# A change to a kernel

A Trainium2 kernel in Tile. Each change is traced through the code before it is run; then its result is given, and at the end why.

## The inputs

From the reference program:

~~~python
D_MODEL = 1024
BATCH = 1
SEQ = 256
DEPTH = 2
EPS = 1e-6
D_FF = -(-8 * D_MODEL // (3 * 256)) * 256
POOL_WINDOWS = (2, 4, 8, 16)
POOL_WIDTH = D_MODEL // 2
POOL_GROUP = POOL_WIDTH // len(POOL_WINDOWS)
HGRN_HEADS = 4
HGRN_DK = 128
HGRN_DV = (D_MODEL // 2) // HGRN_HEADS
HGRN_CHUNK = 64
HGRN_KW = HGRN_HEADS * HGRN_DK
HGRN_VW = HGRN_HEADS * HGRN_DV
HYB_IN = POOL_WIDTH + 2 * HGRN_KW + 2 * HGRN_VW
HYB_OUT = POOL_WIDTH + HGRN_VW
DIL_GROUPS = ((128, 1), (512, 4), (2048, 16))
ATT_HEADS_PER_GROUP = 8
ATT_HEAD_DIM = 64
ATT_GROUP_WIDTH = ATT_HEADS_PER_GROUP * ATT_HEAD_DIM
N_ATT_HEADS = len(DIL_GROUPS) * ATT_HEADS_PER_GROUP
ATT_QKV = 3 * len(DIL_GROUPS) * ATT_GROUP_WIDTH
ATT_OUT = ATT_GROUP_WIDTH
REL_BUCKETS = 32
REL_MAX_DIST = 2048
N_HYB = (DEPTH + 1) // 2
N_ATT = DEPTH // 2
D_MIX = D_MODEL
FOX_HEADS = 8
FOX_HEAD_DIM = 64
FOX_WIDTH = FOX_HEADS * FOX_HEAD_DIM
Q_BLOCK = 128
S5_WIDTH = D_MIX - FOX_WIDTH
S5_GROUP = 16
S5_STATE = 64
def setup_inputs(seed=0):
    out = dict(first_inputs(seed))
    for name, value in second_inputs(seed + 1).items():
        if name != "x":
            out[name + "_2"] = value
    return out
def setup_inputs(seed=0):
    import zlib
    import numpy as np
    out = dict(_drawn_inputs(seed))
    spreads = {}
    factors = {'s5_a_re_2': 64.0,
     's5_a_im_2': 33.464,
     's5_log_dt_2': 41.136,
     's5_b_re_2': 40.496,
     's5_b_im_2': 38.424,
     's5_c_re_2': 51.176,
     's5_c_im_2': 43.112,
     's5_b_glu_2': 52.529,
     'mlstm_conv_b_2': 27.375,
     'mlstm_i_bias_2': 36.987,
     'moe_b_group_2': 22.079,
     'moe_b_expert_2': 26.955}
    for name, (base, spread) in spreads.items():
        noise = np.random.default_rng([zlib.crc32(name.encode()), seed]).standard_normal(out[name].shape)
        drawn = base * np.exp(spread * noise) if base else spread * noise
        out[name] = jnp.asarray(drawn.astype(out[name].dtype))
    for name, factor in factors.items():
        out[name] = (out[name] * factor).astype(out[name].dtype)
    return out
~~~

## The kernel

This version passes the check below. Parts that the changes do not touch are left out, as marked.

~~~python
import math
from contextlib import ExitStack
import numpy as np
import concourse.bass as bass
import concourse.tile as tile
from concourse import mybir
F32 = mybir.dt.float32
F32R = mybir.dt.float32r
BF = mybir.dt.bfloat16
U32 = mybir.dt.uint32
I32 = mybir.dt.int32
AF = mybir.ActivationFunctionType
# ... lines 13 to 23 left out
UNIT = 1024
# ... lines 25 to 73 left out
    P = np.zeros((128, 4, 3, 128), np.float32)
    for g, w in enumerate((2, 4, 8, 16)):
        for s0 in range(2):
# ... lines 77 to 95 left out
def pack(inputs):
    I = {k: _f32(v) for k, v in inputs.items()}
# ... lines 98 to 110 left out
        u.append(form_a(np.concatenate([a, b], axis=2).reshape(1024, 2 * D_FF)))
# ... lines 112 to 168 left out
    cw = I["mlstm_conv_w_2"][0].reshape(4, 2, 8, 128).transpose(3, 2, 1, 0)
# ... lines 170 to 190 left out
class K:
    def __init__(self, tc, a, out, ctx):
        self.tc, self.nc, self.a, self.out = tc, tc.nc, a, out
        nc = self.nc
        E = ctx.enter_context
        self.con = E(tc.tile_pool(name="con", bufs=1))
        self.rawp = E(tc.tile_pool(name="raw", bufs=6))
        self.spl = E(tc.tile_pool(name="spl", bufs=4))
        self.res = E(tc.tile_pool(name="res", bufs=1))
        self.sm = E(tc.tile_pool(name="sm", bufs=2))
        self.tmp = E(tc.tile_pool(name="tmp", bufs=2))
# ... lines 202 to 206 left out
        self.plan = []
        self.ready = []
# ... lines 209 to 212 left out
        self.ident = cm[:, 0:128]
# ... lines 214 to 220 left out
    def later(self):
        st = ExitStack()
# ... lines 223 to 225 left out
    def nm(self, s):
        self.n += 1
        return f"{s}_{self.n}"
    def raw(self, name, i):
        t = self.rawp.tile([128, UNIT], F32, tag="raw", name=self.nm("raw"))
# ... lines 231 to 247 left out
    AHEAD = 2
    def prepare(self):
        nc = self.nc
        name, i = self.plan.pop(0)
        r = self.raw(name, i)
        hi = self.spl.tile([128, UNIT], F32R, tag="whi", name=self.nm("whi"))
        lo = self.spl.tile([128, UNIT], F32R, tag="wlo", name=self.nm("wlo"))
        nc.scalar.copy(hi, r)
        e = nc.gpsimd if (name, i) in self.early else nc.vector
        e.tensor_tensor(lo, r, hi.bitcast(F32), op=ALU.subtract)
        self.ready.append(((name, i), hi, lo))
    def split(self, name, i):
        while self.plan and len(self.ready) <= self.AHEAD:
            self.prepare()
        key, hi, lo = self.ready.pop(0)
# ... lines 263 to 266 left out
    def plan_of(st):
        R = range
        if st == 0:
            return ([("hyb_fq", i) for i in R(8)] + [("hyb_uv", i) for i in R(8)] + [("hyb_g", i) for i in R(4)]
                    + [("hyb_out", i) for i in R(8)])
        if st in (1, 3):
            l = st // 2
            o = [[("ffn_in", l * 44 + 2 * j), ("ffn_in", l * 44 + 2 * j + 1), ("ffn_out", l * 22 + j - 1)] for j in R(22)]
            return o[0][:2] + sum(o[1:], []) + [("ffn_out", l * 22 + 21)]
        if st == 2:
            return [("att_v", i) for i in R(12)] + [("att_qk", i) for i in R(24)] + [("att_out", i) for i in R(4)]
        if st == 4:
            return ([("ev_u", i) for i in R(4)] + [("ev_v", i) for i in R(4)] + [("ev_qk", i) for i in R(8)]
                    + [("ev_out", i) for i in R(4)] + [("s5_glu", i) for i in R(2)]
                    + [("ev_out", i) for i in R(4, 8)])
        if st == 6:
            return ([("od_qk", i) for i in R(16)] + [("od_v", i) for i in R(8)] + [("od_o", i) for i in R(8)]
                    + [("od_out", i) for i in R(8)])
        return []
    def split_act(self, hi, lo, src, eng=None):
        nc = self.nc
        nc.scalar.copy(hi, src)
        (eng or nc.vector).tensor_tensor(lo, src, hi.bitcast(F32), op=ALU.subtract)
    def psw(self, name="pw"):
        return self.pw.tile([128, 512], F32, tag="w", name=self.nm(name))
    def pso(self, name="po"):
        return self.po.tile([128, 512], F32, tag="o", name=self.nm(name))
    def proj_b(self, act, name, u0, nk, ps):
        nc = self.nc
        hi, lo = act
        for kk in range(nk):
            wh, wl = self.split(name, u0 + kk)
            for k2 in range(2):
                k = kk * 2 + k2
                first = (k == 0)
# ... lines 302 to 308 left out
    def proj_a(self, act, name, u, o):
        nc = self.nc
        hi, lo = act
# ... lines 312 to 317 left out
    def proj_a2(self, act, name, u, ps=None):
# ... lines 319 to 332 left out
    def small_a(self, act, w, nm_):
        nc = self.nc
        hi, lo = act
        wh, wl = w
        ps = self.psw(nm_)
# ... lines 338 to 344 left out
    def act_tiles(self):
        hi = self.res.tile([128, 8, 256], F32R, tag="hTh", name=self.nm("hTh"))
        lo = self.res.tile([128, 8, 256], F32R, tag="hTl", name=self.nm("hTl"))
        return hi, lo
    def feat(self, act, t, src, r, s8):
        nc = self.nc
        hi, lo = act
# ... lines 352 to 355 left out
        for q in range(2):
# ... lines 357 to 368 left out
            ks = slice(q * 4, q * 4 + 4)
# ... lines 370 to 373 left out
    def rsqrt(self, vh):
        V = self.nc.vector
# ... lines 376 to 378 left out
        V.tensor_scalar(t.bitcast(I32), vh.bitcast(I32), 1, None, op0=ALU.logical_shift_right)
# ... lines 380 to 406 left out
    def first_norm(self, i):
        act = self.act_tiles()
        s8, ab, _ = self.mods[i]
        for t in range(2):
            r = self.rms_of(self.halves(self.x[t]))
            u = self.tmp.tile([128, D], F32, tag="big", name=self.nm("xa"), bufs=2)
# ... lines 413 to 415 left out
    def join(self, ps, i, nxt):
        nc = self.nc
        act = self.act_tiles()
        gp = self.mods[i][2]
        us, rs = [], []
        for t in range(2):
            u = self.tmp.tile([128, D], F32, tag="big", name=self.nm("pay"), bufs=2)
# ... lines 423 to 429 left out
        for t in range(2):
# ... lines 431 to 434 left out
            if nxt:
                s8, ab, _ = self.mods[i + 1]
# ... lines 437 to 458 left out
    def modulation(self, i, nbs=range(6)):
# ... lines 460 to 462 left out
        for nb in nbs:
# ... lines 464 to 483 left out
            if nb < 2:
                pt = self.psw("modt")
# ... lines 486 to 506 left out
    def ffn(self, act, l, hook=None):
        nc = self.nc
        ps = [[self.pso("fo") for n in range(2)] for t in range(2)]
        with self.tc.tile_pool(name=f"ff{l}", bufs=2) as P:
# ... lines 511 to 543 left out
    def out_proj(self, ps, yact, name, ks, nk):
        yh, yl = yact
        for k in ks:
            self.down(ps, (yh[:, k, :], yl[:, k, :]), name, k, k == 0, k == nk - 1)
    def y_tiles(self):
        yh = self.res.tile([128, 8, 256], F32R, tag="yh", name=self.nm("yh"))
        yl = self.res.tile([128, 8, 256], F32R, tag="yl", name=self.nm("yl"))
        return yh, yl
    def hybrid(self, act):
        nc, tc, a = self.nc, self.tc, self.a
        with tc.tile_pool(name="hy", bufs=1) as P:
            yact = self.y_tiles()
            yh, yl = yact
            M = P.tile([128, 9, 128], F32R, name="hM")
            for i0, i1 in ((0, 8), (8, 9)):
                Mr = self.rawp.tile([128, i1 - i0, 128], F32, tag="raw", name=self.nm("raw"))
# ... lines 560 to 590 left out
            for u in range(2):
# ... lines 592 to 602 left out
                for h in range(2):
                    c = slice(h * 256, h * 256 + 256)
                    hd = u * 2 + h
# ... lines 606 to 614 left out
                for t in range(2):
                    pt = self.psw("hlt")
# ... lines 617 to 627 left out
            def levels(t, g, hp):
# ... lines 629 to 631 left out
                for hh in range(2):
                    h = 2 * hp + hh
                    hs = slice(h * 128, (h + 1) * 128)
# ... lines 635 to 695 left out
            for g in range(4):
                gs = slice(g * 128, (g + 1) * 128)
# ... lines 698 to 715 left out
            for t in range(2):
                po = self.psw("ho")
                for h in range(4):
                    hs = slice(h * 128, (h + 1) * 128)
# ... lines 720 to 726 left out
                for h in range(4):
                    hs = slice(h * 128, (h + 1) * 128)
                    nc.scalar.activation(sq[:, hs], po[:, hs], AF.Square, accum_out=ssq[:, t, h:h + 1])
                r = self.rstd_of(ssq[:, t, :], 1.0 / 128, EPS)
                pt = self.psw("hot")
                for h in range(4):
                    hs = slice(h * 128, (h + 1) * 128)
# ... lines 734 to 752 left out
        ps = self.psw("arb")
# ... lines 754 to 758 left out
    def dilated(self, act):
        nc, tc, a = self.nc, self.tc, self.a
        with tc.tile_pool(name="at", bufs=1) as P:
            yact = self.y_tiles()
            yh, yl = yact
# ... lines 764 to 782 left out
            for pr in range(4):
# ... lines 784 to 794 left out
                for hh in range(2):
                    slot = pr * 2 + hh
                    PT = P.tile([128, 2, 3, 256], F32, tag="apt", name=self.nm("apt"), bufs=2)
                    for t in range(2):
# ... lines 799 to 829 left out
                        for s in range(t + 1):
                            pt = self.psw("apt")
# ... lines 832 to 844 left out
    def ln_setup(self, i):
        nc = self.nc
        gr = self.res.tile([128, D], F32, tag="gp", name=self.nm("lngr"), bufs=2)
        br = self.res.tile([128, D], F32, tag="gp", name=self.nm("lnbr"), bufs=2)
        nc.sync.dma_start(out=gr, in_=self.a["ln_g"][i:i + 1, :].to_broadcast([128, D]))
        nc.sync.dma_start(out=br, in_=self.a["ln_b"][i:i + 1, :].to_broadcast([128, D]))
        b8 = self.sm.tile([8, 128], F32, tag="s8", name=self.nm("lnb8"))
        nc.sync.dma_start(out=b8, in_=self.a["ln_b"][i].rearrange("(k n) -> k n", k=8))
        return gr, br, b8
    def ln(self, ps, cols_, last=False):
        nc = self.nc
        gr, br, b8 = cols_
        V = nc.vector
# ... lines 858 to 860 left out
            z = self.tmp.tile([128, D], F32, tag="big", name=self.nm("lnz"), bufs=2)
# ... lines 862 to 886 left out
    def s5_tables(self, P):
# ... lines 888 to 891 left out
        are, aim = pr[:, 0], pr[:, 1]
# ... lines 893 to 926 left out
        v.tensor_tensor(den, are, are, op=ALU.mult)
# ... lines 928 to 940 left out
        for q in range(4):
            js = slice(q * 4, q * 4 + 4)
            E = P.tile([128, 4, 2, 256], F32, tag="s5E", name=self.nm("s5E"), bufs=2)
# ... lines 944 to 967 left out
    def s5_maps(self, P):
# ... lines 969 to 971 left out
        c0 = self.rawp.tile([128, 2, 16, 32], F32, tag="raw", name=self.nm("raw"))
# ... lines 973 to 985 left out
    def even(self, act):
        nc, tc, a = self.nc, self.tc, self.a
        with tc.tile_pool(name="ev", bufs=1) as P:
            yact = self.y_tiles()
            yh, yl = yact
# ... lines 991 to 1012 left out
            def state_space(jj):
                bt = self.rawp.tile([128, 4, 2, 128], F32, tag="raw", name=self.nm("raw"))
# ... lines 1015 to 1017 left out
                    tb = self.rawp.tile([128, 2, 2, 256], F32, tag="raw", name=self.nm("raw"))
# ... lines 1019 to 1021 left out
                for q in range(4):
                    j = jj * 4 + q
                    cb = tabs[q // 2][:, q % 2, 0:1, :].to_broadcast([128, 2, 256])
                    sb = tabs[q // 2][:, q % 2, 1:2, :].to_broadcast([128, 2, 256])
# ... lines 1026 to 1036 left out
                    mg = self.s5m[:, j:j + 1].to_broadcast([128, 256])
                    for i in range(2):
                        nc.vector.tensor_tensor_scan(h[:, i, :], mg, m1[:, i, :], 0.0, ALU.mult, ALU.add)
                    oc = P.tile([128, 2, 256], F32, tag="eoc", name=self.nm("eoc"), bufs=4)
                    os_ = P.tile([128, 2, 256], F32, tag="eos", name=self.nm("eos"), bufs=4)
                    nc.gpsimd.tensor_tensor(oc, h, cb, op=ALU.mult)
                    nc.gpsimd.tensor_tensor(os_, h, sb, op=ALU.mult)
                    outs.append((j, oc, os_))
                py = self.psw("ey")
                terms = ((0, 0, 0), (0, 1, 2), (1, 0, 2), (1, 1, 1))
                for ti, (w, i, ci) in enumerate(terms):
                    for q, (j, oc, os_) in enumerate(outs):
                        nc.tensor.matmul(py[32 * q:32 * q + 32, 0:256], s5c[:, ci, j, :], (oc, os_)[w][:, i, :],
# ... lines 1050 to 1056 left out
            def fox(pr):
# ... lines 1058 to 1064 left out
                for hh in range(2):
                    hd = pr * 2 + hh
                    PT = P.tile([128, 2, 256], F32, tag="ept", name=self.nm("ept"), bufs=2)
                    PTs.append(PT)
                    sel = self.ident[0:8, hd:hd + 1].to_broadcast([8, 128])
                    ps = self.pso("es")
                    pt = self.pso("ept")
                    for t in range(2):
# ... lines 1073 to 1088 left out
                        for s in range(t + 1):
                            nc.tensor.transpose(pt[:, (t + s) * 128:(t + s + 1) * 128], sc[:, s * 128:(s + 1) * 128], self.ident)
                        nc.scalar.copy(PT[:, 0:t + 1, ts], pt[:, t * 128:t * 128 + W].rearrange("p (s t) -> p s t", t=128))
                po = self.pso("eo")
                for hh in range(2):
                    hd = pr * 2 + hh
                    o = po[hh * 64:hh * 64 + 64, 0:256]
                    vs = slice(hd * 64, hd * 64 + 64)
                    nc.tensor.matmul(o, v[:, 0, vs], PTs[hh][:, 0, :], start=True, stop=False)
                    nc.tensor.matmul(o[:, 128:256], v[:, 1, vs], PTs[hh][:, 1, 128:256], start=False, stop=True)
                nc.scalar.copy(yh[:, pr, :], po[:, 0:256])
                nc.vector.tensor_tensor(yl[:, pr, :], po[:, 0:256], yh[:, pr, :].bitcast(F32), op=ALU.subtract)
# ... lines 1101 to 1103 left out
            for t in range(2):
                nc.scalar.copy(v[:, t, :], pv[t])
# ... lines 1106 to 1112 left out
            self.split_act(yh[:, 4:8, :], yl[:, 4:8, :], yg)
            wl = [self.split("s5_glu", kk) for kk in range(2)]
            pgs = [self.psw("eg") for _ in range(2)]
            for n in range(4):
                o = pgs[n // 2][:, (n % 2) * 256:(n % 2) * 256 + 256]
                for k in range(4):
                    wh, wlo = wl[k // 2]
                    c2 = slice(k % 2 * 512 + n * 128, k % 2 * 512 + n * 128 + 128)
                    nc.tensor.matmul(o, wh[:, c2], yh[:, 4 + k, :], start=(k == 0), stop=False)
                    nc.tensor.matmul(o, wh[:, c2], yl[:, 4 + k, :], start=False, stop=False)
                    nc.tensor.matmul(o, wlo[:, c2], yh[:, 4 + k, :], start=False, stop=(k == 3))
            for n in range(4):
# ... lines 1125 to 1128 left out
                self.split_act(yh[:, 4 + n, :], yl[:, 4 + n, :], yg[:, n, :])
            self.out_proj(acc, yact, "ev_out", range(4, 8), 8)
            return acc
    def logsig_tok(self, fT, c0, fb, lf, P, pre):
        nc = self.nc
        n = lf.shape[-1]
        pt = self.psw("lst")
        for t in range(2):
            nc.tensor.transpose(pt[:, t * 32:(t + 1) * 32], fT[:, t * 128:(t + 1) * 128], self.ident[0:32, 0:32])
        z = P.tile([128, 2, n], F32, name=pre + "lsz")
        src = pt[:, 0:64].rearrange("p (t h) -> p t h", t=2)
        nc.vector.tensor_tensor(z, src[:, :, c0:c0 + n], fb[:, None, :].to_broadcast([128, 2, n]), op=ALU.add)
# ... lines 1141 to 1145 left out
        return pt
    def mlstm(self, act):
        nc, tc, a = self.nc, self.tc, self.a
        with tc.tile_pool(name="ml", bufs=1) as P:
            yact = self.y_tiles()
            yh, yl = yact
            pf = self.small_a(act, self.small_w("od_if"), "mf")
            fT = P.tile([32, 256], F32, name="mfT")
            nc.scalar.copy(fT, pf)
            bb = P.tile([128, 16], F32, name="mbb")
            nc.sync.dma_start(out=bb, in_=a["od_bias"][0:1, :].to_broadcast([128, 16]))
            lf = P.tile([128, 2, 8], F32, name="mlf")
            pt = self.logsig_tok(fT, 8, bb[:, 8:16], lf, P, "m")
            li = P.tile([128, 2, 8], F32, name="mli")
            nc.vector.tensor_tensor(li, pt[:, 0:64].rearrange("p (t h) -> p t h", t=2)[:, :, 0:8],
                                    bb[:, None, 0:8].to_broadcast([128, 2, 8]), op=ALU.add)
# ... lines 1162 to 1164 left out
            nc.tensor.matmul(pc[:8, 256:384], li[:, 0, :], self.ident, start=True, stop=True)
            nc.tensor.matmul(pc[:8, 384:512], li[:, 1, :], self.ident, start=True, stop=True)
# ... lines 1167 to 1174 left out
            for i in range(2):
                for t in range(2):
                    nc.tensor.transpose(pm[:, (i * 2 + t) * 8:(i * 2 + t) * 8 + 8], cm[:, i, t * 128:(t + 1) * 128],
                                        self.ident[0:8, 0:8])
# ... lines 1179 to 1185 left out
            for hd in range(8):
                p = self.proj_a2(act, "od_qk", hd * 2, self.pso("mqk"))
                qk = P.tile([128, 2, 256], F32, tag="mqk", name=self.nm("mqk"), bufs=2)
                for i in range(2):
                    z = p[:, i * 256:(i + 1) * 256]
                    nc.scalar.activation(qk[:, i, :], z, AF.Identity, bias=cv[:, hd, i, 4:5], scale=cv[:, hd, i, 3:4])
                    for tap in (2, 1, 0):
                        d = 3 - tap
                        nc.vector.scalar_tensor_tensor(qk[:, i, d:256], z[:, 0:256 - d], cv[:, hd, i, tap:tap + 1],
                                                       qk[:, i, d:256], op0=ALU.mult, op1=ALU.add)
                nc.scalar.activation(qs[:, hd], qk, AF.Silu)
            PT = P.tile([128, 8, 2, 256], F32, name="mPT")
            def scores(hd):
                sel = self.ident[0:8, hd:hd + 1].to_broadcast([8, 128])
                pg = self.psw("mg")
                ps = self.psw("ms")
                pt = self.psw("mpt")
                for t in range(2):
# ... lines 1204 to 1209 left out
                    nc.scalar.activation(dm, dm, AF.Exp, bias=ncm[:, t, hd:hd + 1])
                    nc.tensor.matmul(ps[:, cs], qs[:, hd, 0, ts], qs[:, hd, 1, 0:W], start=True, stop=True)
# ... lines 1212 to 1216 left out
                    nc.vector.tensor_tensor(dn, dn, emt[:, t, hd:hd + 1], op=ALU.max)
# ... lines 1218 to 1220 left out
                    for s in range(t + 1):
                        nc.tensor.transpose(pt[:, (t + s) * 128:(t + s + 1) * 128], dm[:, s * 128:(s + 1) * 128], self.ident)
                    nc.scalar.copy(PT[:, hd, 0:t + 1, ts], pt[:, cs].rearrange("p (s t) -> p s t", t=128))
            v = P.tile([128, 2, 1024], F32, name="mv")
            for n in range(2):
# ... lines 1226 to 1229 left out
                for t in range(2):
                    nc.scalar.copy(v[:, t, n * 512:(n + 1) * 512], pv[t])
            for u in range(4):
# ... lines 1233 to 1236 left out
                for hh in range(2):
                    hd = 2 * u + hh
                    vs = slice(hd * 128, hd * 128 + 128)
                    o = po[:, hh * 256:hh * 256 + 256]
                    nc.tensor.matmul(o, v[:, 0, vs], PT[:, hd, 0, :], start=True, stop=False)
                    nc.tensor.matmul(o[:, 128:256], v[:, 1, vs], PT[:, hd, 1, 128:256], start=False, stop=True)
                y = P.tile([128, 2, 256], F32, tag="myo", name=self.nm("myo"), bufs=2)
                nc.vector.tensor_tensor(y, po.rearrange("p (c t) -> p c t", c=2), so, op=ALU.mult)
                self.split_act(yh[:, 2 * u:2 * u + 2, :], yl[:, 2 * u:2 * u + 2, :], y)
# ... lines 1246 to 1248 left out
    def gating(self, act, gw, gb, P):
# ... lines 1250 to 1253 left out
        nc.scalar.copy(gT, pg)
        pt = self.psw("gt")
        for t in range(2):
            nc.tensor.transpose(pt[:, t * 32:(t + 1) * 32], gT[:, t * 128:(t + 1) * 128], self.ident[0:32, 0:32])
        lg = P.tile([128, 2, 20], F32, name="glg")
        v.tensor_tensor(lg, pt[:, 0:64].rearrange("p (t h) -> p t h", t=2)[:, :, 0:20],
                        gb[:, None, :].to_broadcast([128, 2, 20]), op=ALU.add)
        k = [0]
        def T(shape):
            k[0] += 1
            return P.tile(shape, F32, name=f"gs{k[0]}")
        def first_of(eq):
            c = T([128, 2, 4])
# ... lines 1267 to 1269 left out
            o = T([128, 2, 4])
            v.scalar_tensor_tensor(o, c, 1.0, eq, op0=ALU.is_equal, op1=ALU.mult)
# ... lines 1272 to 1274 left out
        m = T([128, 2, 1])
        v.tensor_reduce(m, g, axis=AX.X, op=ALU.max)
        d = T(B4)
        v.tensor_tensor(d, g, m.to_broadcast(B4), op=ALU.subtract)
        eq = T(B4)
        v.tensor_scalar(eq, d, 0.0, None, op0=ALU.is_equal)
        ohg = first_of(eq)
        e = T(B4)
        nc.scalar.activation(e, d, AF.Exp)
        s = T([128, 2, 1])
        v.tensor_reduce(s, e, axis=AX.X, op=ALU.add)
        gval = T([128, 2, 1])
        v.reciprocal(gval, s)
        pr = T([128, 2, 4, 4])
        ea = lg[:, :, 4:20].rearrange("p t (g j) -> p t g j", g=4)
        for t in range(2):
            v.tensor_tensor(pr[:, t], ea[:, t], ohg[:, t, :, None].to_broadcast([128, 4, 4]), op=ALU.mult)
        sel = T(B4)
        for t in range(2):
            v.tensor_reduce(sel[:, t, :], pr[:, t].rearrange("p g j -> p j g"), axis=AX.X, op=ALU.add)
        m2 = T([128, 2, 1])
        v.tensor_reduce(m2, sel, axis=AX.X, op=ALU.max)
        v.tensor_tensor(sel, sel, m2.to_broadcast(B4), op=ALU.subtract)
        ex = T(B4)
        nc.scalar.activation(ex, sel, AF.Exp)
        sx = T([128, 2, 1])
        v.tensor_reduce(sx, ex, axis=AX.X, op=ALU.add)
        v.reciprocal(sx, sx)
        v.tensor_tensor(ex, ex, sx.to_broadcast(B4), op=ALU.mult)
        v1 = T([128, 2, 1])
        v.tensor_reduce(v1, ex, axis=AX.X, op=ALU.max)
        eq1 = T(B4)
        v.tensor_tensor(eq1, ex, v1.to_broadcast(B4), op=ALU.is_equal)
        oh1 = first_of(eq1)
        ex2 = T(B4)
        v.scalar_tensor_tensor(ex2, oh1, -2.0, ex, op0=ALU.mult, op1=ALU.add)
        v2 = T([128, 2, 1])
        v.tensor_reduce(v2, ex2, axis=AX.X, op=ALU.max)
        eq2 = T(B4)
        v.tensor_tensor(eq2, ex2, v2.to_broadcast(B4), op=ALU.is_equal)
        oh2 = first_of(eq2)
        sv = T([128, 2, 1])
        v.tensor_tensor(sv, v1, v2, op=ALU.add)
        v.reciprocal(sv, sv)
        v.tensor_tensor(sv, sv, gval, op=ALU.mult)
        oh12 = T(B4)
        v.tensor_tensor(oh12, oh1, oh2, op=ALU.add)
        mask = P.tile([128, 2, 4, 4], BF, name="gmask")
        for t in range(2):
            v.tensor_tensor(mask[:, t], ohg[:, t, :, None].to_broadcast([128, 4, 4]),
                            oh12[:, t, None, :].to_broadcast([128, 4, 4]), op=ALU.mult)
        v.tensor_tensor(oh1, oh1, v1.to_broadcast(B4), op=ALU.mult)
        v.tensor_tensor(oh2, oh2, v2.to_broadcast(B4), op=ALU.mult)
        v.tensor_tensor(oh1, oh1, oh2, op=ALU.add)
        v.tensor_tensor(oh1, oh1, sv.to_broadcast(B4), op=ALU.mult)
        comb = T([128, 2, 4, 4])
        for t in range(2):
            v.tensor_tensor(comb[:, t], ohg[:, t, :, None].to_broadcast([128, 4, 4]),
# ... lines 1333 to 1339 stand in the diff
        acc = self.acc_tiles()
        with tc.tile_pool(name=f"moe{l}", bufs=1) as P:
            order = []
# ... lines 1343 to 1363 stand in the diff
                k, t = fifo.pop(0)
                assert k == (e, i), (k, e, i)
                return t
            y0, y1 = self.y_tiles()
            xh = y0.rearrange("p k t -> p (k t)").rearrange("p (t d) -> p t d", t=2)
            xl = y1.rearrange("p k t -> p (k t)").rearrange("p (t d) -> p t d", t=2)
            for t in range(2):
                nc.scalar.copy(xh[:, t, :], self.x[t])
                V.tensor_tensor(xl[:, t, :], self.x[t], xh[:, t, :].bitcast(F32), op=ALU.subtract)
            io = P.tile([128, 64], F32, name="io")
            nc.sync.dma_start(out=io, in_=a["c_iota"])
            gw = self.small_w("moe_gw", l)
            gb = P.tile([128, 20], F32, name="ggb")
            nc.sync.dma_start(out=gb, in_=a["moe_gb"][l:l + 1, :].to_broadcast([128, 20]))
            fetch(len(ring))
            tri = P.tile([128, 256], BF, name="tri")
            nc.gpsimd.tensor_copy(tri, self.triu)
            one = P.tile([128, 128], BF, name="oneb")
            nc.gpsimd.memset(one, 1.0)
            comb, mask = self.gating(act, gw, gb, P)
            pr = self.psw("rk")
            nc.tensor.matmul(pr[:, 0:16], tri[:, 0:128], mask[:, 0, :], start=True, stop=True)
            nc.tensor.matmul(pr[:, 16:32], tri[:, 128:256], mask[:, 0, :], start=True, stop=False)
            nc.tensor.matmul(pr[:, 16:32], tri[:, 0:128], mask[:, 1, :], start=False, stop=True)
            for t in range(2):
# ... lines 1389 to 1404 stand in the diff
                V.scalar_tensor_tensor(rem, pr[:, 32:48], c, rem, op0=ALU.is_gt, op1=ALU.add)
            totf = P.tile([128, 1], F32, name="totf")
            V.tensor_reduce(totf, rem, axis=AX.X, op=ALU.add)
# ... lines 1408 to 1432 stand in the diff
                cw = P.tile([128, 1], F32, tag="cw", name=self.nm("cw"), bufs=3)
                oT = P.tile([128, 256], F32R, tag="oT", name=self.nm("oT"), bufs=2)
                V.tensor_scalar(oT, pt[:, 0:256], 0.0, None, op0=ALU.not_equal)
# ... lines 1436 to 1455 stand in the diff
                    V.scalar_tensor_tensor(yl[:, c], y[n], cw, yh[:, c].bitcast(F32), op0=ALU.mult, op1=ALU.subtract)
                return yh, yl
            def scatter(oT, ys, first, last):
                yh, yl = ys
                for t in range(2):
                    for n in range(2):
                        c = slice(n * 512, n * 512 + 512)
# ... lines 1463 to 1502 stand in the diff
                    return P.tile(shape, dt, tag=f"v{k[0]}", name=self.nm("v"))
                has = T([128, 16])
                V.tensor_scalar(has, rem, 0.0, None, op0=ALU.is_gt)
                cs = T([128, 16])
                V.tensor_tensor_scan(cs, self.ones[:, 0:16], has, 0.0, ALU.mult, ALU.add)
                sel = T([128, 16])
                V.scalar_tensor_tensor(sel, cs, 1.0, has, op0=ALU.is_equal, op1=ALU.mult)
# ... lines 1510 to 1522 stand in the diff
                V.scalar_tensor_tensor(sc, sel, 1.0, rem, op0=ALU.mult, op1=ALU.mult, accum_out=r1)
                pb = T([128, 2])
                cb = T([128, 2])
                for t in range(2):
                    V.scalar_tensor_tensor(sc, sel, 1.0, pos[:, t, :], op0=ALU.mult, op1=ALU.mult,
                                           accum_out=pb[:, t:t + 1])
                    V.scalar_tensor_tensor(sc, sel, 1.0, comb[:, t, :], op0=ALU.mult, op1=ALU.mult,
                                           accum_out=cb[:, t:t + 1])
                V.scalar_tensor_tensor(pb, r1.to_broadcast([128, 2]), -64.0, pb, op0=ALU.mult, op1=ALU.add)
                V.tensor_tensor(rem, rem, sel, op=ALU.subtract)
                oh = T([128, 2, 2, 64], F32R)
                oc = T([128, 2, 2, 64])
                for t in range(2):
                    V.tensor_tensor(oh[:, t], io[:, None, :].to_broadcast([128, 2, 64]),
                                    pb[:, t:t + 1, None].to_broadcast([128, 2, 64]), op=ALU.is_equal)
                    V.tensor_scalar(oc[:, t], oh[:, t].bitcast(F32), cb[:, t:t + 1], None, op0=ALU.mult)
                xg = T([128, 1024])
                for n in range(2):
                    ps = self.psw("xg")
                    c = slice(n * 512, n * 512 + 512)
                    for t in range(2):
                        o = oh[:, t].rearrange("p h s -> p (h s)")
                        nc.tensor.matmul(ps, o, xh[:, t, c], start=(t == 0), stop=False)
# ... lines 1546 to 1558 stand in the diff
                        k_ = i * 2 + k2
                        for h in range(2):
# ... lines 1561 to 1577 stand in the diff
        return acc
    def run(self, lo=0, hi=8):
        nc, tc = self.nc, self.tc
        act = None
        self.plan = [u for st in range(lo, min(hi, 5)) for u in self.plan_of(st)]
        self.early = {u for st in range(lo + 1, 7) for u in self.plan_of(st)[:3]}
        if lo == 6:
            self.plan = self.plan_of(6)
        self.hi = hi
        def hook(P):
            self.s5_tables(P)
            self.att_bias(P)
        if lo < 4:
            self.mod_setup()
            for _ in self.modulation(lo, (0, 1, 2, 3)):
                pass
            self.bg.append(self.modulation(lo, (4, 5)))
        if 1 < lo < 5:
            with tc.tile_pool(name="s5t", bufs=2) as P:
                hook(P)
        for st in range(lo, hi):
            if st < 4:
                if st == lo and st < 3 and st + 1 < hi:
                    self.bg.append(self.modulation(st + 1))
                self.every = self.EVERY[st]
                if act is None:
                    act = self.first_norm(st)
                if st == 0:
                    ps = self.hybrid(act)
                elif st == 2:
                    ps = self.dilated(act)
                else:
                    ps = self.ffn(act, st // 2, hook if st == 1 else None)
                self.drain()
                if st < 2 and st + 2 < hi:
                    self.bg.append(self.modulation(st + 2))
                act = self.join(ps, st, st < 3 and st + 1 < hi)
# ... lines 1615 to 1627 stand in the diff
                nc.sync.dma_start(out=self.out[t * 128:(t + 1) * 128, :], in_=self.x[t])
    def raw_feat(self):
        nc = self.nc
        act = self.act_tiles()
        for t in range(2):
            self.feat(act, t, self.x[t], None, None)
        return act
def build(tc, aps, out, lo=0, hi=8):
    with ExitStack() as ctx:
        k = K(tc, aps, out, ctx)
        k.dram = ctx.enter_context(tc.tile_pool(name="dr", bufs=1, space=DRAM))
        k.run(lo, hi)
def kernel(**inputs):
    import concourse.bacc as bacc
# ... lines 1642 to 1644 left out
    aps = {n: nc.dram_tensor(f"in_{n}", v.shape, mybir.dt.from_np(v.dtype), kind="ExternalInput").ap()
           for n, v in arrays.items()}
    out = nc.dram_tensor("out_0", (S, D), F32, kind="ExternalOutput").ap()
# ... lines 1648 to 1651 left out
~~~

## The check

Each version is built for the chip and then run in the instruction-level simulator with its race detector on. The run must end, and the outputs must be finite and agree with the reference within bounds. A version can fail by a data race, a semaphore race, a deadlock, NaN or inf, wrong values, a read of memory that it has not written, or a refusal by the build. The simulator fills memory that was never written with NaN and refuses most reads of bytes that still belong to an earlier tile. Tile gives a tile its slot at its first write; tiles of one tag take their slots in the order in which the code first writes them, while other ready work may be reordered; a deadlock over slots is found when the kernel is built.

## Change 1, to the kernel above

~~~diff
--- before.py
+++ after.py
@@ -1333,7 +1333,13 @@
                             oh1[:, t, None, :].to_broadcast([128, 4, 4]), op=ALU.mult)
         return comb.rearrange("p t g j -> p t (g j)"), mask.rearrange("p t g j -> p t (g j)")
     CAP = 64
-    MW = 4
+    MW = 8
+    def gate_up(self, G, xT, s0, w, i, c0, c1):
+        for k2 in range(2):
+            k = i * 2 + k2
+            for h in range(2):
+                self.nc.tensor.matmul(G[64 * h:64 * h + 64, :], xT[:, k, s0 + 64 * h:s0 + 64 * h + 64],
+                                      w[h][:, k2 * 512 + c0:k2 * 512 + c1], start=(k == 0), stop=(k == 7))
     def moe(self, act, l):
         nc, tc, a = self.nc, self.tc, self.a
         V = nc.vector
@@ -1343,21 +1349,24 @@
             for p in range(8):
                 for i in (0, 1, 2, 3, 4, 5):
                     order += [(2 * p, i), (2 * p + 1, i)]
-            ring = ["whi", "raw", "wlo", "raw", "mw"] * 4 + ["raw"] * 6
-            ring = ["whi", "wlo", "raw"] * 4 + ["raw"] * 2 + ["mw"] * self.MW
-            pools = {"whi": self.spl, "wlo": self.spl, "raw": self.rawp, "mw": P}
+            ring = ["ab"] + ["mw"] * self.MW + ["whi", "wlo", "raw"] * 4 + ["raw", "big", "gp"] * 2
+            pools = {"whi": self.spl, "wlo": self.spl, "raw": self.rawp, "mw": P, "ab": self.res, "gp": self.res,
+                     "big": self.tmp}
+            bufs = {"mw": self.MW, "gp": 2}
             fifo = []
             nf = [0]
             def tile_of(kind):
-                kw = {"bufs": self.MW} if kind == "mw" else {}
+                kw = {"bufs": bufs[kind]} if kind in bufs else {}
                 return pools[kind].tile([128, UNIT], F32, tag=kind, name=self.nm("mw"), **kw)
+            def place():
+                nf[0] += 1
+                return tile_of(ring[(nf[0] - 1) % len(ring)])
             def fetch(n=1):
                 for _ in range(n):
                     if not order:
                         return
                     e, i = order.pop(0)
-                    t = tile_of(ring[nf[0] % len(ring)])
-                    nf[0] += 1
+                    t = place()
                     nc.sync.dma_start(out=t, in_=a["moe_w"][l * 16 + e, i])
                     fifo.append(((e, i), t))
             def get(e, i):
@@ -1389,16 +1398,6 @@
                 nc.tensor.matmul(pr[:, 32:48], one, mask[:, t, :], start=(t == 0), stop=(t == 1))
             pos = P.tile([128, 2, 16], F32, name="pos")
             V.tensor_tensor(pos, pr[:, 0:32].rearrange("p (t e) -> p t e", t=2), mask, op=ALU.mult)
-            OH = P.tile([128, 2, 1024], F32R, name="OH")
-            OC = P.tile([128, 2, 1024], F32, name="OC")
-            for g in range(4):
-                gs = slice(g * 256, g * 256 + 256)
-                for t in range(2):
-                    o = OH[:, t, gs].rearrange("p (e s) -> p e s", e=4)
-                    V.tensor_tensor(o, io[:, None, :].to_broadcast([128, 4, 64]),
-                                    pos[:, t, g * 4:g * 4 + 4, None].to_broadcast([128, 4, 64]), op=ALU.is_equal)
-                    nc.gpsimd.tensor_tensor(OC[:, t, gs].rearrange("p (e s) -> p e s", e=4), o.bitcast(F32),
-                                            comb[:, t, g * 4:g * 4 + 4, None].to_broadcast([128, 4, 64]), op=ALU.mult)
             rem = P.tile([128, 16], F32, name="rem")
             V.tensor_scalar(rem, pr[:, 32:48], 64.0, None, op0=ALU.is_gt)
             for c in (128.0, 192.0):
@@ -1408,25 +1407,32 @@
             tot = P.tile([128, 1], I32, name="tot")
             V.tensor_copy(tot, totf)
             def gather(g):
+                OH = P.tile([128, 2, 256], F32R, tag="OH", name=self.nm("OH"), bufs=2)
+                OC = P.tile([128, 2, 256], F32, tag="OC", name=self.nm("OC"), bufs=2)
+                for t in range(2):
+                    o = OH[:, t, :].rearrange("p (e s) -> p e s", e=4)
+                    V.tensor_tensor(o, io[:, None, :].to_broadcast([128, 4, 64]),
+                                    pos[:, t, g * 4:g * 4 + 4, None].to_broadcast([128, 4, 64]), op=ALU.is_equal)
+                    nc.gpsimd.tensor_tensor(OC[:, t, :].rearrange("p (e s) -> p e s", e=4), o.bitcast(F32),
+                                            comb[:, t, g * 4:g * 4 + 4, None].to_broadcast([128, 4, 64]), op=ALU.mult)
                 tag = ("hTh", "hTl")[g % 2]
                 xT = self.res.tile([128, 8, 256], F32, tag=tag, name=self.nm("xT"))
-                gs = slice(g * 256, g * 256 + 256)
                 for q in range(4):
                     ps = self.psw("xg")
                     for kk in range(2):
                         ks = slice((q * 2 + kk) * 128, (q * 2 + kk) * 128 + 128)
                         o = ps[:, kk * 256:kk * 256 + 256]
                         for t in range(2):
-                            nc.tensor.matmul(o, xh[:, t, ks], OH[:, t, gs], start=(t == 0), stop=False)
-                            nc.tensor.matmul(o, xl[:, t, ks], OH[:, t, gs], start=False, stop=(t == 1))
+                            nc.tensor.matmul(o, xh[:, t, ks], OH[:, t, :], start=(t == 0), stop=False)
+                            nc.tensor.matmul(o, xl[:, t, ks], OH[:, t, :], start=False, stop=(t == 1))
                     evac(xT[:, q * 2:q * 2 + 2, :], ps.rearrange("p (k t) -> p k t", k=2), q)
-                return xT
+                return xT, OC
             def evac(dst, v, q):
                 if q % 2:
                     V.tensor_copy(dst, v)
                 else:
                     nc.scalar.copy(dst, v)
-            def back(oc, S_):
+            def back(oc):
                 pt = self.psw("oT")
                 for t in range(2):
                     nc.tensor.transpose(pt[:, t * 128:(t + 1) * 128], oc[t], self.ident)
@@ -1436,20 +1442,18 @@
                 V.tensor_reduce(cw, pt[:, 0:256], axis=AX.X, op=ALU.add)
                 return oT, cw
             def hidden(G):
-                n = G.shape[1]
-                s = P.tile([128, 2, 128], F32, tag="hs", name=self.nm("hs"), bufs=2)
-                nc.scalar.activation(s[:, 0:n, :], G[:, :, 0, :], AF.Silu)
-                h = P.tile([128, 2, 128], F32, tag="hd", name=self.nm("hd"), bufs=2)
-                V.tensor_tensor(h[:, 0:n, :], s[:, 0:n, :], G[:, :, 1, :], op=ALU.mult)
+                s = P.tile([128, 128], F32, tag="hs", name=self.nm("hs"), bufs=2)
+                nc.scalar.activation(s, G[:, 0, :], AF.Silu)
+                h = P.tile([128, 128], F32, tag="hd", name=self.nm("hd"), bufs=2)
+                V.tensor_tensor(h, s, G[:, 1, :], op=ALU.mult)
                 pt = self.psw("hT")
-                for f in range(n):
-                    nc.tensor.transpose(pt[:, f * 128:(f + 1) * 128], h[:, f, :], self.ident)
-                hT = P.tile([128, 2, 128], F32, tag="hT", name=self.nm("hT"), bufs=2)
-                nc.scalar.copy(hT[:, 0:n, :], pt[:, 0:n * 128].rearrange("p (f s) -> p f s", f=n))
+                nc.tensor.transpose(pt[:, 0:128], h, self.ident)
+                hT = P.tile([128, 128], F32, tag="hT", name=self.nm("hT"), bufs=2)
+                nc.scalar.copy(hT, pt[:, 0:128])
                 return hT
             def scaled(y, cw):
-                yh = P.tile([128, 1024], F32R, tag="yh", name=self.nm("yh"), bufs=2)
-                yl = P.tile([128, 1024], F32R, tag="yl", name=self.nm("yl"), bufs=2)
+                yh = P.tile([128, 1024], F32R, tag="yh", name=self.nm("yh"), bufs=1)
+                yl = P.tile([128, 1024], F32R, tag="yl", name=self.nm("yl"), bufs=1)
                 for n in range(2):
                     c = slice(n * 512, n * 512 + 512)
                     nc.scalar.activation(yh[:, c], y[n], AF.Copy, scale=cw)
@@ -1463,40 +1467,7 @@
                         ts = slice(t * 128, t * 128 + 128)
                         nc.tensor.matmul(acc[t][n], oT[:, ts], yh[:, c], start=first, stop=False, skip_group_check=True)
                         nc.tensor.matmul(acc[t][n], oT[:, ts], yl[:, c], start=False, stop=last, skip_group_check=True)
-            xT = gather(0)
-            late = None
-            for p in range(8):
-                G = self.psw("mg")
-                for i in range(4):
-                    w = [get(2 * p + h, i) for h in range(2)]
-                    for k2 in range(2):
-                        k = i * 2 + k2
-                        for h in range(2):
-                            s0 = (p % 2) * 128 + 64 * h
-                            nc.tensor.matmul(G[64 * h:64 * h + 64, :], xT[:, k, s0:s0 + 64],
-                                             w[h][:, k2 * 512:(k2 + 1) * 512], start=(k == 0), stop=(k == 7))
-                    fetch(2)
-                if late is not None:
-                    scatter(*late)
-                oT, cw = back([OC[:, t, p * 128:(p + 1) * 128] for t in range(2)], 128)
-                hT = hidden(G.rearrange("p (f h c) -> p f h c", f=2, h=2))
-                if p % 2 == 1 and p < 7:
-                    xT = gather(p // 2 + 1)
-                y = [self.psw("my") for n in range(2)]
-                for f in range(2):
-                    w = [get(2 * p + h, 4 + f) for h in range(2)]
-                    for n in range(2):
-                        for h in range(2):
-                            nc.tensor.matmul(y[n][64 * h:64 * h + 64, :], hT[:, f, 64 * h:64 * h + 64],
-                                             w[h][:, n * 512:(n + 1) * 512], start=(f == 0), stop=(f == 1))
-                    fetch(2)
-                late = (oT, scaled(y, cw), p == 0, p == 7)
-            scatter(*late)
-            if l == 0 and self.hi > 6:
-                self.plan = self.plan_of(6)
-                while len(self.ready) <= self.AHEAD:
-                    self.prepare()
-            def block(b):
+            def front(b):
                 k = [0]
                 def T(shape, dt=F32):
                     k[0] += 1
@@ -1510,13 +1481,13 @@
                 sc = T([128, 16])
                 ef = T([128, 1])
                 V.scalar_tensor_tensor(sc, sel, 1.0, io[:, 0:16], op0=ALU.mult, op1=ALU.mult, accum_out=ef)
-                V.tensor_scalar(ef, ef, float(l * 16 - 1), None, op0=ALU.add)
+                V.tensor_scalar(ef, ef, float(l * 16 - 1), float(l * 16), op0=ALU.add, op1=ALU.max)
                 ei = T([128, 1], I32)
                 V.tensor_copy(ei, ef)
                 e = nc.values_load(ei[0:1, 0:1], engines=[mybir.EngineType.SP], min_val=l * 16, max_val=l * 16 + 15)
                 w = []
                 for i in range(6):
-                    t = tile_of("raw")
+                    t = place() if b == 0 else tile_of("mw")
                     nc.sync.dma_start(out=t, in_=a["moe_w"][bass.ds(e, 1), i].rearrange("o p n -> (o p) n"))
                     w.append(t)
                 r1 = T([128, 1])
@@ -1546,13 +1517,14 @@
                         nc.tensor.matmul(ps, o, xl[:, t, c], start=False, stop=(t == 1))
                     nc.scalar.copy(xg[:, c], ps)
                 xb = T([128, 8, 128])
-                for q in range(4):
+                for q in range(2):
                     ps = self.psw("xt")
-                    for kk in range(2):
-                        k_ = q * 2 + kk
+                    for kk in range(4):
+                        k_ = q * 4 + kk
                         nc.tensor.transpose(ps[:, kk * 128:kk * 128 + 128], xg[:, k_ * 128:(k_ + 1) * 128], self.ident)
-                    evac(xb[:, q * 2:q * 2 + 2, :], ps[:, 0:256].rearrange("p (k t) -> p k t", k=2), q)
-                oT, cw = back([oc[:, t].rearrange("p h s -> p (h s)") for t in range(2)], 128)
+                    evac(xb[:, q * 4:q * 4 + 4, :], ps.rearrange("p (k t) -> p k t", k=4), q)
+                return w, xb, back([oc[:, t].rearrange("p h s -> p (h s)") for t in range(2)])
+            def rest(w, xb, oT, cw):
                 G = self.psw("mg")
                 for i in range(4):
                     for k2 in range(2):
@@ -1561,17 +1533,64 @@
                             c0 = k2 * 512 + h * 256
                             nc.tensor.matmul(G[64 * h:64 * h + 64, 0:256], xb[:, k_, 64 * h:64 * h + 64],
                                              w[i][:, c0:c0 + 256], start=(k_ == 0), stop=(k_ == 7))
-                hT = hidden(G[:, 0:256].rearrange("p (f h c) -> p f h c", f=1, h=2))
+                hT = hidden(G[:, 0:256].rearrange("p (h c) -> p h c", h=2))
                 y = [self.psw("my") for n in range(2)]
                 for n in range(2):
                     for h in range(2):
-                        nc.tensor.matmul(y[n][64 * h:64 * h + 64, :], hT[:, 0, 64 * h:64 * h + 64],
+                        nc.tensor.matmul(y[n][64 * h:64 * h + 64, :], hT[:, 64 * h:64 * h + 64],
                                          w[4 + h][:, n * 512:(n + 1) * 512], start=True, stop=True)
                 scatter(oT, scaled(y, cw), False, True)
+            xT, OC = gather(0)
+            late = None
+            for p in range(8):
+                s0 = (p % 2) * 128
+                parts = ((0, 512),) if p < 7 else ((0, 256), (256, 512))
+                ws = None
+                Gs = []
+                for c0, c1 in parts:
+                    G = self.psw("mg")[:, 0:c1 - c0]
+                    if ws is None:
+                        ws = []
+                        for i in range(4):
+                            ws.append([get(2 * p + h, i) for h in range(2)])
+                            if p == 7:
+                                continue
+                            self.gate_up(G, xT, s0, ws[i], i, c0, c1)
+                            fetch(2)
+                    if p == 7:
+                        for i in range(4):
+                            self.gate_up(G, xT, s0, ws[i], i, c0, c1)
+                    Gs.append(G)
+                if late is not None:
+                    scatter(*late)
+                oT, cw = back([OC[:, t, s0:s0 + 128] for t in range(2)])
+                hT = []
+                for G in Gs:
+                    v = G.rearrange("p (f h c) -> p f h c", h=2, c=128)
+                    hT += [hidden(v[:, f]) for f in range(v.shape[1])]
+                if p % 2 == 1 and p < 7:
+                    xT, OC = gather(p // 2 + 1)
+                y = [self.psw("my") for n in range(2)]
+                for f in range(2):
+                    w = [get(2 * p + h, 4 + f) for h in range(2)]
+                    for n in range(2):
+                        for h in range(2):
+                            nc.tensor.matmul(y[n][64 * h:64 * h + 64, :], hT[f][:, 64 * h:64 * h + 64],
+                                             w[h][:, n * 512:(n + 1) * 512], start=(f == 0), stop=(f == 1))
+                    fetch(2)
+                late = (oT, scaled(y, cw), p == 0, p == 7)
+                if p == 6:
+                    first = front(0)
+            scatter(*late)
+            if l == 0 and self.hi > 6:
+                self.plan = self.plan_of(6)
+                while len(self.ready) <= self.AHEAD:
+                    self.prepare()
             n = nc.values_load(tot[0:1, 0:1], min_val=0, max_val=7)
             def more(b):
                 with tc.If(n > b):
-                    block(b)
+                    w, xb, (oT, cw) = first if b == 0 else front(b)
+                    rest(w, xb, oT, cw)
                     if b < 6:
                         more(b + 1)
             more(0)
@@ -1615,13 +1634,12 @@
             else:
                 if act is None:
                     act = self.raw_feat()
-                c = self.ln_setup(st - 4)
-                if st == 4:
-                    ps = self.even(act)
-                elif st == 6:
-                    ps = self.mlstm(act)
+                if st % 2:
+                    ps = self.moe(act, (st - 5) // 2)
+                    c = self.ln_setup(st - 4)
                 else:
-                    ps = self.moe(act, (st - 5) // 2)
+                    c = self.ln_setup(st - 4)
+                    ps = self.even(act) if st == 4 else self.mlstm(act)
                 act = self.ln(ps, c, last=(st == 7))
         if hi < 8:
             for t in range(2):
~~~

### Trace

1. Hunks in order.
- `MW` 4 to 8; new `gate_up` with a column range.
- New `ring`: `["ab"] + ["mw"]*8 + ["whi","wlo","raw"]*4 + ["raw","big","gp"]*2`; new `pools`, `bufs`, `place`.
- The whole-size `OH`/`OC` are removed; `gather(g)` builds [128,2,256] ones, two bufs, and returns `OC`.
- `back` loses an argument. `hidden` handles one 128-wide slice. `yh`/`yl` go from 2 bufs to 1.
- `block(b)` is split into `front(b)` (routing, weight DMA, gather, `back`) and `rest`. `ef` gains `max`. Weights come from `place()` for b=0 and from `mw` afterwards. `xb` is evacuated in two banks.
- The main loop is rewritten: p=7 uses two 256-column passes, and `front(0)` runs after p=6.
- `ln_setup` moves behind `moe` for odd stages.

2. Ring arithmetic. The length is 1+8+12+6 = 27. Per ring: whi 4, wlo 4, raw 4+2 = 6, mw 8, big 2, gp 2, ab 1. The pools give spl 4, raw 6, tmp 2, res 1; `bufs` gives mw 8 and gp 2. So the tile displaced by placement k is always k-27, for every tag. `fetch(len(ring))` fills 0..26. At p=0, after `gate_up` for i=0 (tiles 0 and 1), `fetch(2)` places 27 (ab, displacing 0) and 28 (mw, displacing 1). Both have had their last reader written. Each p consumes 12 and fetches 12, so this holds throughout. There are 96 orders; 27+60 = 87 are placed after p=4, and p=5 places the remaining nine, 87..95, displacing 60..68, the first nine tiles of p=5, each after its use. Order is empty from then on. No slot cycle arises here.

3. p=7 takes all eight gate/up tiles before any matmul and does not fetch. Could it starve? Its tiles are 84..95, all placed during p=5 (84..86 during p=4). `get` asserts the order (2p+h, i), and the loop asks i=0..3 with h=0,1, matching `order`. It closes.

4. Columns at p=7: `w[h][:, k2*512+c0:k2*512+c1]` with (0,256) and (256,512). The original split is `(f h c)` with h=2, c=128, so f=0 is columns 0:256. Each G is 256 wide, v has one f, and `hT` ends with two entries in order f=0, f=1. For p<7, G is 512 wide and v has two. `hT[f]` feeds `get(..., 4+f)`, as before. The halves G[0:64] and G[64:128] lie in separate quadrants, so each `start` clears only its own bits; the Trainium skill's PSUM page states that the clear covers one bank by the quadrants written. Two Gs come from two `psw` calls, hence separate banks.

5. PSUM rotation: the buffer count of `pw` is left out. Written order at p=7 is G, G, oT, hT, hT, y, y. Each G is last read by its `hidden` before y is written, and the oT bank is read inside `back`. Peak simultaneous need is small: two Gs plus one.

6. OH/OC. `gather(0)` serves p=0,1; `gather(p//2+1)` runs after p=1,3,5, after that p's `back`. `back` reads `OC[:, t, s0:s0+128]` with s0=(p%2)*128, equal to the old global p*128 within group p//2. One-hot equality uses pos columns g*4..g*4+3, as before. GpSimd writes OC in SBUF from SBUF, which is legal.

7. oT has bufs=2. Order around the end: oT(6), oT(front 0), oT(7). Does oT(7) need a slot held until `rest`? It displaces oT(6), whose reader is `scatter(*late)` at p=7, written before `back`. front's oT keeps its own slot until `rest`. In `front(1)` the next oT takes either slot after `scatter`/`rest(0)`. cw has 3 and is freed in `scaled`. With one `yh`, `scaled` at p is written after `scatter` of p-1. `hT` has two bufs and two per p; both are read by y before the next p writes. No cycle.

8. `front(0)` is now unconditional, so n=0 must be harmless. With rem all 0, has and sel are 0, ef = 0 + (l*16-1), and `op1=ALU.max` lifts it to l*16, within `min_val`. pb becomes 0, cb 0, outputs finite and unused. For a real overflow, ef-1+l*16 is at least l*16, so the max changes nothing. `rem` is decremented once before `front(1)`; `tot` was formed from the original rem earlier. Tags v1.. have one buffer; xb of `front(0)` is read in `rest(0)`, written before `front(1)` writes again.

9. Which slots does `front(0)` take? nf=96, and 96 mod 27 = 15: whi, wlo, raw, whi, wlo, raw, displacing 69..74, which belong to p=5 and p=6 and are used. w[0] and w[3] sit in whi, w[1] and w[4] in wlo, and are read by `rest` inside `tc.If(n > 0)`. In between, for l=0, `while len(self.ready) <= self.AHEAD` calls `prepare`. If the plan is spent after stage 4, it runs three times: three whi, three wlo, three raw. The whi slots hold 90, 93 (p=7, released) and 96, 99 (front). So hi#1 and hi#2 fit, but hi#3 must wait for w[0], released only after the If. Is that a deadlock?

10. Following hi#3: its copy waits for the release of w[0]; that release needs `rest(0)` in the If unit. What does the If unit need? `tot`, w, xb, oT, PSUM tag w, and the mw tiles of `front(1..)`. None of them is hi#3, and nothing in the If writes whi, wlo or raw. raw r#3 stays occupied until hi#3, but `front(b>=1)` now uses `tile_of("mw")`, not raw, so that loop does not close. mw has 8 slots whose last tiles are 82..89, read by p=7; `front(2)` needs four of `front(1)`'s six, read in `rest(1)`. So the dependence graph has no cycle; a cycle would appear only if an If could not be placed ahead of an earlier-written stalled copy. Ready work may be reordered, and an If is one discrete unit. First-write order within whi is kept: hi#3 is still the next whi. The residual risk is the treatment of the If boundary.

11. `gp` and `big`. `ln_setup` of the even stage is consumed by `ln` before `moe`, and now `ln_setup` follows `moe`, so gp's ring tiles (last 77 and 80, p=6) are released before gr and br. big's last ring tiles, 76 and 79, are p=6 too, before lnz. Keeping the old `ln_setup` position would have held both gp slots; the move removes that. The other writer of "ab" is in omitted lines.

12. Space in `P`: mw +16 KiB; OH and OC -4 each; hs, hd, hT -1 each; yh and yl -4 each. Net -3 KiB. tmp and gp tiles are [128,1024] F32, as the existing ones; the unit is the same size.

13. xb: four 128-column transposes fill one bank, `ps.rearrange("p (k t) -> p k t", k=4)` to xb[:, q*4:q*4+4]; q=0 and 1 cover k 0..7. Correct.

14. Weighing: values, slot rotation and PSUM use close. The riskiest access is hi#3 in `prepare`, waiting for w[0]; it closes on `tile_of("mw")` for b>=1, which leaves the If independent of it. If it fails, a slot deadlock at build is the first candidate. The forecast is a pass, with that doubt.

Verdict before the run: it passes the check (chance of passing: 64 in 100).

### Result

The version deadlocked.

~~~text
DeadlockException: Deadlock detected!
Tile v_2170_11057 (needed by I-10993, BassTileConditionalBlock from kernel.py::1591) is waiting for a slot of tag 'v13' of pool 'moe0' (bufs=1); all of that tag's slots are held by v_2109_10806.
If the tiles on a line above must be live at the same time, raise bufs= for their tag or give some of them another tag.
  line 1666, in kernel: with tile.TileContext(nc) as tc:
~~~

## Trying a fix

The message says that a conditional block needs v_2170 of tag 'v13' in 'moe0', bufs=1, while v_2109 holds it. Counting T calls in front (has, cs, sel, sc, ef, ei, r1, pb, cb, oh, oc, xg, xb), the thirteenth is xb. Change 1 writes front(0)'s xb before the If, but `rest(w, xb, oT, cw)` reads it inside. That If is one scheduling unit and contains more(1), so the outside xb likely stays held until the whole unit ends, while front(1) inside it needs the one slot. A repair that keeps front(0)'s xb before the If and more(1) inside it must give the two xb tiles different slots. The ring's next place, 102, is a raw tile of equal size that displaces tile 75 of p=6; it costs no space, unlike a second buffer. The other carried tiles need nothing: oT keeps one spare slot, cw two, and later weights use mw.

~~~diff
--- before.py
+++ after.py
@@ -1517,5 +1517,5 @@
                         nc.tensor.matmul(ps, o, xl[:, t, c], start=False, stop=(t == 1))
                     nc.scalar.copy(xg[:, c], ps)
-                xb = T([128, 8, 128])
+                xb = (place() if b == 0 else T([128, UNIT])).rearrange("p (k t) -> p k t", k=8)
                 for q in range(2):
                     ps = self.psw("xt")
~~~

front(0)'s xb now sits in raw, which nothing inside the If writes, so v13 is free for front(1) and rotates within the nested blocks. Of six raw slots, w[2], w[5] and xb hold three, leaving three for the prepare calls. No space is added. The doubt is the third whi tile of prepare, which waits for w[0] until the If ends; it closes only if the If may be scheduled ahead of that copy. A pass is favoured. Chance of passing: 70 in 100.

The patched version deadlocked.

~~~text
DeadlockException: Deadlock detected!
Tile oT_2175_11074 (needed by I-10993, BassTileConditionalBlock from kernel.py::1591) is waiting for a slot of tag 'oT' of pool 'moe0' (bufs=2); only 1 of that tag's slots is held (by oT_2114_10823), but this control-flow block can't start until as many are free as its body uses.
If the tiles on a line above must be live at the same time, raise bufs= for their tag or give some of them another tag.
  line 1666, in kernel: with tile.TileContext(nc) as tc:
~~~

### A second try, on top of the first

The message for v13 is gone; the first patch cured it but fell short by clearing oT and cw on a slot count alone. The new message says that this block can't start until as many slots of tag oT are free as its body uses. front(0)'s oT_2114 holds one of the two oT slots until the outermost block, which contains rest(0), ends. The fronts for b=1..6 inside write six more oT tiles and need both. cw has the same slip: three slots, one carried in, six more tiles written. Change 1's split at `return w, xb, back(...)` carries both across. This repair puts them under tags that the body never writes; raising bufs would probably raise the body's need too. The carried weights and xb sit in whi, wlo and raw, which the body does not write.

~~~diff
--- before.py
+++ after.py
@@ -1433,10 +1433,10 @@
                 else:
                     nc.scalar.copy(dst, v)
-            def back(oc):
+            def back(oc, b=1):
                 pt = self.psw("oT")
                 for t in range(2):
                     nc.tensor.transpose(pt[:, t * 128:(t + 1) * 128], oc[t], self.ident)
-                cw = P.tile([128, 1], F32, tag="cw", name=self.nm("cw"), bufs=3)
-                oT = P.tile([128, 256], F32R, tag="oT", name=self.nm("oT"), bufs=2)
+                cw = P.tile([128, 1], F32, tag="cw" if b else "cw0", name=self.nm("cw"), bufs=3 if b else 1)
+                oT = P.tile([128, 256], F32R, tag="oT" if b else "oT0", name=self.nm("oT"), bufs=2 if b else 1)
                 V.tensor_scalar(oT, pt[:, 0:256], 0.0, None, op0=ALU.not_equal)
                 V.tensor_reduce(cw, pt[:, 0:256], axis=AX.X, op=ALU.add)
@@ -1524,5 +1524,5 @@
                         nc.tensor.transpose(ps[:, kk * 128:kk * 128 + 128], xg[:, k_ * 128:(k_ + 1) * 128], self.ident)
                     evac(xb[:, q * 4:q * 4 + 4, :], ps.rearrange("p (k t) -> p k t", k=4), q)
-                return w, xb, back([oc[:, t].rearrange("p h s -> p (h s)") for t in range(2)])
+                return w, xb, back([oc[:, t].rearrange("p h s -> p (h s)") for t in range(2)], b)
             def rest(w, xb, oT, cw):
                 G = self.psw("mg")
~~~

All tiles carried into the block now hold slots of whi, wlo, raw, oT0 and cw0, none written inside it. The main loop's oT and cw are released by scatter and scaled before it, and all eight mw slots by p=7. oT0 adds 1 KiB and cw0 a few bytes, within the 3 KiB that change 1 freed. The remaining doubt is prepare's third whi copy, which waits for w[0] beyond the block; a pass is likelier than not. Chance of passing: 77 in 100.

The patched version passed the check.

The run confirms that the xb, oT and cw patches together remove the slot deadlock; the patched version was not run on a chip. The second message named only oT, so the cw hunk is not proven on its own. The patch cures the fault for the check and adds no wait to the block. It gives up 1 KiB for `oT0`, a small `cw0` slot, and one raw slot kept through the block. The try's "All tiles carried into the block" holds only for the tiles that `front(0)` makes: `rem`, `pos`, `io`, `xh` and `xl`, among others, are also written before the block and read in it, but the block writes no new tile into their slots.

## Why change 1 failed

Tile schedules an `If` as one discrete unit and releases a tile only after all its accessors. A tile written before the block and read in it therefore keeps its slot until the outermost block ends.

The second message adds a count for tag `oT`: as it puts it, this block can't start until as many slots are free as its body uses, so here the spare slot does not help, since the body needs both. By that rule `cw` would fail as `oT` does, though no message names it.

Before the change, `block(b)` wrote and read each of these tiles within one block, so no such tile from outside held a slot. `v1` to `v12` are last read inside `front`, so `front(0)`'s copies are free before the block.

On a chip. The build stops while the instructions are being ordered, so no program exists and nothing reaches a chip.

The trace in hindsight. Step 8 went wrong: "xb of `front(0)` is read in `rest(0)`, written before `front(1)` writes again." It treated textual order inside the block as enough to free the slot. Following `w, xb, (oT, cw) = first if b == 0 else front(b)` into `more(b + 1)`, nested in the same `If`, would have shown the clash.

Step 10 used the discrete-unit rule but checked only `whi`, `wlo`, `raw` and `mw`. Its "So the dependence graph has no cycle" is therefore false, and so is step 14's claim that slot rotation closes. Its doubt about hi#3 and `w[0]` was no obstacle: the patched version leaves those weights in `whi` and `wlo` and passes.

Step 7 is also false. It let `front(1)`'s oT take either slot and freed `cw` in `scaled`, but for `front(0)` both last until the outermost block ends, and one held slot is enough to keep the block nested in it from starting.

Two smaller slips decided nothing: step 10's mw tiles 82 and 83 belong to p=6, and step 3's "all placed during p=5" contradicts its own parenthesis.

To carry over. When a change moves a producer out of a `tc.If` but leaves its reader inside, list every tile that crosses the boundary and check whether the block, nested blocks included, writes that tag again. A crossing tile keeps its slot until the outermost block ends, and a nested block that does not use it cannot start until as many slots of its tag are free as its body uses. Spare slots are enough only where they cover all that the body uses.
